# A change to a kernel

A Trainium2 kernel in raw Bass for eight cores. Each change is traced through the code before it is run; then its result is given, and at the end why.

## The inputs

From the reference program:

~~~python
D_MODEL = 1024
BATCH = 4
SEQ = 4096
DEPTH = 1
DEC_BATCH = 16
DEC_SEQ = 32
PAST_LEN = 1024
CHUNK = 64
N_HEADS = 16
N_KV_HEADS = 2
HEAD_DIM = 64
Q_PER_KV = N_HEADS // N_KV_HEADS
WINDOW = 128
WINDOW_CHUNKS = WINDOW // CHUNK
D_POOL = D_MODEL // 2
N_POOL_GROUPS = 4
POOL_GROUP = D_POOL // N_POOL_GROUPS
POOL_WINDOWS = (2, 4, 8, 16)
POOL_HIST = max(POOL_WINDOWS) - 1
D_Q = N_HEADS * HEAD_DIM
D_KV = N_KV_HEADS * HEAD_DIM
D_IN = D_POOL + D_Q + 2 * D_KV + 2 * D_MODEL
SPLITS = (D_POOL, D_POOL + D_Q, D_POOL + D_Q + D_KV, D_POOL + D_Q + 2 * D_KV, D_POOL + D_Q + 2 * D_KV + D_MODEL)
D_FF = 2816
EPS = 1e-6
kernel_name = "streaming_pool_swa_hybrid_step"
def setup_inputs(seed: int = 0) -> dict:
    key = jax.random.key(seed)
    ks = jax.random.split(key, 32)
    nrm = lambda i, shape, s: jax.random.normal(ks[i], shape, jnp.float32) * s
    gain = lambda i, shape: 1.0 + 0.05 * jax.random.normal(ks[i], shape, jnp.float32)
    L = DEPTH
    return {
        "x_prompt": nrm(0, (BATCH, SEQ, D_MODEL), 1.0),
        "x_sample": nrm(1, (DEC_BATCH, DEC_SEQ, D_MODEL), 1.0),
        "state_pool": nrm(2, (L, DEC_BATCH, POOL_HIST, D_POOL), 1.0),
        "cache_k": nrm(3, (L, DEC_BATCH, WINDOW, N_KV_HEADS, HEAD_DIM), 1.0),
        "cache_v": nrm(4, (L, DEC_BATCH, WINDOW, N_KV_HEADS, HEAD_DIM), 1.0),
        "norm_ffn1": gain(5, (L, D_MODEL)),
        "ffn1_w_in": nrm(6, (L, D_MODEL, 2 * D_FF), D_MODEL ** -0.5),
        "ffn1_w_out": nrm(7, (L, D_FF, D_MODEL), D_FF ** -0.5),
        "norm_mix": gain(8, (L, D_MODEL)),
        "w_in": nrm(9, (L, D_MODEL, D_IN), D_MODEL ** -0.5),
        "b_gate": nrm(10, (L, 2, D_MODEL), 0.1),
        "pool_w": nrm(11, (L, N_POOL_GROUPS, POOL_GROUP, POOL_GROUP), POOL_GROUP ** -0.5),
        "pool_b": nrm(12, (L, N_POOL_GROUPS, POOL_GROUP), 0.02),
        "pool_scale": gain(13, (L, D_POOL)),
        "q_norm": gain(14, (L, HEAD_DIM)),
        "k_norm": gain(15, (L, HEAD_DIM)),
        "sinks": nrm(16, (L, N_HEADS), 0.5),
        "w_pool_proj": nrm(17, (L, D_POOL, D_MODEL), D_POOL ** -0.5),
        "w_attn_proj": nrm(18, (L, D_Q, D_MODEL), D_Q ** -0.5),
        "w_out": nrm(19, (L, D_MODEL, D_MODEL), D_MODEL ** -0.5),
        "norm_ffn2": gain(20, (L, D_MODEL)),
        "ffn2_w_in": nrm(21, (L, D_MODEL, 2 * D_FF), D_MODEL ** -0.5),
        "ffn2_w_out": nrm(22, (L, D_FF, D_MODEL), D_FF ** -0.5),
    }
~~~

## The kernel

This version passes the check below. Parts that the changes do not touch are left out, as marked.

~~~python
import numpy as np
import concourse.bass as bass
import concourse.mybir as mybir
from concourse.bass_utils import run_bass_kernel_spmd
F32 = mybir.dt.float32
BF16 = mybir.dt.bfloat16
AF = mybir.ActivationFunctionType
ALU = mybir.AluOpType
D = 1024
KC = 8
DFF = 2816
NJ = 22
DIN = 3840
EPS = 1e-6
NG = 5
GW = 448
TOK = NG * GW
HALO = 128
MAIN = 2048
TM = TOK - HALO
NCH = TOK // 64
NSLOT = 7
BM = 22
BA = 29
BB = 37
BO = 45
BF2 = 49
NA = 71
QUARTERS = [list(range(0, 5)), list(range(5, 10)), list(range(10, 16)), list(range(16, 22))]
HEAD = {1: 5, 2: 2}
NCOL = 160
C_GQ, C_GK, C_BGA, C_BGB, C_PSC, C_PB, C_SINK, C_MASK, C_ZERO, C_EPS, C_INV, C_G1, C_G2, C_G3 = \
    0, 1, 2, 10, 18, 22, 26, 38, 39, 40, 44, 108, 116, 124
C0 = [GW * g for g in range(NG)]
MC0 = [HALO] + C0[1:]
MN = [GW - HALO] + [GW] * (NG - 1)
LOC = [HALO] + [0] * (NG - 1)
class Signal:
    def __init__(self, nc, name, counted, step=1):
        self.sem = nc.alloc_semaphore(name)
        self.name, self.step, self.count = name, step, 0
        self.now = {}
        self.values = counted.get(name)
        counted[name] = self.now
    def __call__(self, *event):
        assert event not in self.now, (self.name, event)
        self.count += self.step
        self.now[event] = self.count
        return self.sem, self.step
    def value(self, event):
        if self.values is None:
            return 1
        if not event:
            return max(self.values.values())
        return self.values[event]
class Engine:
    def __init__(self, engine):
        self.engine = engine
        self.met = {}
    def wait_ge(self, signal, *event):
        v = signal.value(event)
        if self.met.get(signal.name, 0) < v:
            self.engine.wait_ge(signal.sem, v)
            self.met[signal.name] = v
def ffn_steps(f):
    for qi, js in enumerate(QUARTERS):
        head = js[:HEAD[f]] if qi == 0 else []
        for g in range(NG):
            for j in head:
                yield "gu", qi, j, g
        for j in js[len(head):]:
            for g in range(NG):
                yield "gu", qi, j, g
        for g in range(NG):
            for m in range(KC):
                yield "op", qi, g, m
def mixer_steps():
    for g in range(NG):
        if g < NG - 1:
            seq = ["k", "v0", "u3", "q0", "v1", "q1", "u2", "q2y3", "q3", "u1", "q4y2", "q5", "u0", "q6y1", "q7y0"]
        else:
            seq = ["k", "v0", "u3", "v1", "q0", "u2", "q1y3", "u1", "q2y2", "u0", "q3y1", "q4y0", "q5", "q6", "q7"]
        for s in seq:
            y = (g - 1, int(s[3])) if len(s) > 2 and g else None
            yield s[0], g, int(s[1:2] or 0), y
UNITS = [("m", pc) for pc in range(2, NCH - 1)] + [("s", s) for s in range(2)]
NU = len(UNITS)
def program(counted):
    nc = bass.Bass("TRN2", target_bir_lowering=False)
    def din(name, shape):
        return nc.dram_tensor(name, list(shape), F32, kind="ExternalInput").ap()
    def dout(name, shape):
        return nc.dram_tensor(name, list(shape), F32, kind="ExternalOutput").ap()
# ... lines 94 to 114 left out
    xsp = nc.dram_tensor("xsp", [128, NG, KC, GW], F32, kind="Internal").ap()
    base = ((nc.sbuf_base + 63) // 64) * 64
    def at(name, shape, dt, off):
        esz = 4 if dt == F32 else 2
        n = esz
        for s in shape[1:]:
            n *= s
        assert off % 4 == 0 and off + n <= nc.sbuf_top, (name, off, n, nc.sbuf_top)
        return nc.alloc_sbuf_tensor_at(name, list(shape), dt, offset=off), off + ((n + 31) // 32) * 32
    def many(name, count, shape, dt, off):
        out = []
        for i in range(count):
            t, off = at("%s%d" % (name, i), shape, dt, off)
            out.append(t)
        return out, off
# ... lines 130 to 136 left out
    cv_, cur = at("colv", [128, NCOL], F32, cur)
    esk, cur = at("esk", [128, 12], F32, cur)
    bsc, cur = at("bsc", [128, 4], F32, cur)
    hbg, cur = at("hbg", [128, 16], F32, cur)
    dn, cur = at("dn", [128, 8], F32, cur)
    scr = cur
    NSQ = 4
# ... lines 144 to 146 left out
    m0 = cur
    sqa, e = at("sqa", [128, GW], F32, scr + NSQ * GW * 2)
    sqb, e = at("sqb", [128, GW], BF16, e)
    assert e <= scr + (NSQ + 3) * GW * 2
    PT, e = many("PT", 2, [128, 3, 512], BF16, scr)
    yt, e = at("yt", [128, 4, 128], BF16, e)
    tg, e = at("tg", [128, GW], F32, e)
    assert e <= m0
    tb, e = many("tb", 2, [128, GW], F32, scr)
    pb_, e = many("pb", 2, [128, GW], F32, e)
    assert e <= m0
    Abuf, e = at("Abuf", [128, 6, TOK], BF16, m0)
    Wo, e = many("Wo", 2, [128, 6, D], BF16, e)
    sqx, e = many("sqx", 8, [128, GW], BF16, e)
    qT, e = at("qT", [128, 8, TM], BF16, m0)
    mt_off = e
    x4 = x_off + 4 * KC * GW * 4
    mT = [None]
    for g in range(1, NG):
        t, e = at("mT%d" % g, [128, KC, GW], BF16, e)
        mT.append(t)
    ub, e = many("ub", 2, [128, 4, 16 + GW], F32, mt_off)
    SS, e = many("S", 4, [128, 16 + GW], F32, e)
    ktm, e = many("ktm", 2, [128, GW], BF16, e)
    vtm, e = many("vtm", 2, [128, 4, 128], BF16, e)
    kT, e = at("kT", [128, 2, NCH, 2, 64], BF16, x_off)
    Vb, e = at("Vb", [128, NCH, 2, 2, 65], BF16, e)
    ya, e = at("ya", [128, 4, TM], BF16, e)
    kfp, e = at("kfp", [128, 128], F32, e)
    kfs, e = at("kfs", [128, 64], F32, e)
    vfp, e = at("vfp", [128, 128], F32, e)
    vfs, e = at("vfs", [64, 128], F32, e)
    assert e <= x4
    ksT, e = at("ksT", [128, 2, 2, 2, 2, 64], BF16, x4)
    Vs, e = at("Vs", [128, 2, 2, 2, 2, 65], BF16, e)
    Vn, e = at("Vn", [64, 2, 2, 2, 65], BF16, e)
    kns, e = at("kns", [128, 2, 2, 2, 32], BF16, e)
    usT, e = at("usT", [128, 4, 96], F32, e)
    Su, e = many("Su", 2, [128, 96], F32, e)
    mT[0], e = at("mT0", [128, KC, GW - HALO], BF16, e)
    assert e <= ring_off
    ps = nc.alloc_psum_tensor("ps", [128, 8, 512], F32)
    psb = ps.bitcast(BF16)
    def signal(name, step=1):
        return Signal(nc, name, counted, step)
    GU = signal("gate_up")
    OP = signal("out_proj")
    ST = signal("norm_stat")
    PJ = signal("projection")
    QS = signal("qk_stat")
    YM = signal("pool_map")
    SC = signal("scores")
    PV = signal("attended")
    TR = signal("turned")
    GA = signal("gate_a")
    PA = signal("proj_a")
    GB = signal("gate_b")
    PB = signal("proj_b")
    MO = signal("mixer_out")
    ES = signal("sink_exp")
    SI = signal("silu")
    SQ = signal("square")
    LN = signal("norm_ln")
    RS = signal("norm_rstd")
    QQ = signal("qk_square")
    QL = signal("qk_ln")
    QR = signal("qk_rstd")
    EX = signal("exps")
    TG = signal("tanh_a")
    TB = signal("tanh_b")
    CO = signal("consts")
    MU = signal("gated")
    RE = signal("residual")
    HN = signal("normed")
    KN = signal("k_normed")
    VC = signal("v_copied")
    UC = signal("u_copied")
    YS = signal("pooled")
    YD = signal("pool_mapped")
    QN = signal("q_normed")
    DA = signal("denominator")
    DR = signal("reciprocal")
    YT = signal("weighted")
    QC = signal("q_replaced")
    MT = signal("mixed_a")
    PD = signal("gated_b")
    MA = signal("mixed")
    XO = signal("mixer_residual")
    KZ = signal("kv_cleared")
    KO = signal("kv_ones")
    SZ = signal("sample_cleared")
    SO = signal("sample_ones")
    UH = signal("u_halo")
    UA = signal("u_added")
    UD = signal("u_window")
    US = signal("u_sample")
    SA = signal("sample_added")
    SD = signal("sample_window")
    SS3 = signal("squares_summed")
    KP = signal("sample_keys")
    COL = signal("colv_in", 16)
    XIN = [[signal("x_in%d%d" % (g, hf), 16) for hf in range(2)] for g in range(NG)]
    RING = [signal("ring%d" % i, 16) for i in range(NSLOT)]
    WO = [signal("wo%d" % i, 16) for i in range(2)]
    IDN = signal("ident_in", 16)
    PWI = signal("pw_in", 16)
    XSP = [signal("x_spill%d" % g, 16) for g in range(NG)]
    XRE = [signal("x_back%d" % g, 16) for g in range(NG)]
    KSP = [signal("k_spread%d" % g, 16) for g in range(NG)]
    VSP = [signal("v_spread%d" % g, 16) for g in range(NG)]
    VNI = signal("v_new", 16)
    USI = signal("u_state", 16)
    CKI = signal("cache_in", 16)
    OUT = signal("outputs", 16)
    def slot(i):
        return ring[:, 2048 * (i % NSLOT):2048 * (i % NSLOT) + 2048]
    def wblk(i, na=8):
        return slot(i).rearrange("p (a b) -> p a b", a=na)
# ... lines 265 to 269 left out
        for kind, qi, a, b in ffn_steps(f):
# ... lines 271 to 279 left out
    for kind, g, i, y in list(mixer_steps()) + [("", NG, 0, (NG - 1, c)) for c in (3, 2, 1, 0)]:
# ... lines 281 to 295 left out
    def qk_done(s):
        return (KN, s[1]) if s[0] == "k" else (QN, s[1], s[2])
    def pe_program():
# ... lines 299 to 358 left out
        def qk_stat(s):
            n = GW if s[0] == "k" else MN[s[1]]
            x = qk_at[s]
            pe.wait_ge(QQ, *s)
            if x >= 2:
                pe.wait_ge(QL, *qk_steps[x - 2])
            else:
                pe.wait_ge(LN, 2, NG - 1)
            T.matmul(ps[:, 6 + x % 2, 0:n], lhsT=cb[:, 1, :], rhs=sqt[x % NSQ][:, 0:n], start=True,
                     stop=True).then_inc(*QS(*s))
        def pool_map(g, c):
            n = MN[g]
            bk = mix_bank["y", g, c]
            pe.wait_ge(PWI, "pw")
            pe.wait_ge(YS, g, c)
            if g == NG - 1:
                pe.wait_ge(YS, "sample", c, 1)
            if mix_empties["y", g, c]:
                pe.wait_ge(*mix_empties["y", g, c])
            T.matmul(ps[:, bk, 0:n], lhsT=Wpw[:, c, :], rhs=ya[:, c, MC0[g] - HALO:MC0[g] - HALO + n], start=True,
                     stop=True).then_inc(*YM(g, c))
        pe.wait_ge(RE, 1, 3, NG - 1, KC - 1)
        for x, (kind, g, i, y) in enumerate(mixer_steps()):
            if y:
                pool_map(*y)
            pe.wait_ge(HN, 2, g, KC - 1)
            bk = mix_bank[kind, g, i]
            if (kind, i) != ("v", 1) and mix_empties[kind, g, i]:
# ... lines 387 to 394 left out
            elif kind == "v":
                for t in (2 * i, 2 * i + 1):
                    t0 = C0[g] + 128 * t
                    M = 128 if t < 3 else 64
# ... lines 399 to 408 left out
            if x == 0:
                for kc in (6, 7):
                    stat(2, NG - 1, kc)
            if x and main_steps[x - 1] in qk_at:
                qk_stat(main_steps[x - 1])
        qk_stat(main_steps[-1])
        for c in (3, 2, 1, 0):
            pool_map(NG - 1, c)
        def scores(u):
            kind, x = UNITS[u]
            if u:
                pe.wait_ge(EX, u - 1)
            else:
                pe.wait_ge(QN, NG - 1, 7)
                pe.wait_ge(YD, NG - 1, 0)
                pe.wait_ge(QL, "q", NG - 1, 7)
            if kind == "m":
                pe.wait_ge(KSP[x // 7])
                for i in range(3):
                    for h in range(2):
                        mm = T.matmul(ps[:, i, 256 * h:256 * h + 256],
                                      lhsT=kT[:, h, x - 2 + i, :, :].rearrange("p a b -> p (a b)"),
                                      rhs=qT[:, 4 * h:4 * h + 4, 64 * x - HALO:64 * x - HALO + 64], start=True, stop=True)
                mm.then_inc(*SC(u))
            else:
                tm = TM - 64 + 32 * x
                pe.wait_ge(CKI)
                pe.wait_ge(KP)
                for i in range(2):
                    for h in range(2):
                        T.matmul(ps[:, 0, 256 * i + 128 * h:256 * i + 128 * h + 128],
                                 lhsT=ksT[:, x, h, i, :, :].rearrange("p a b -> p (a b)"),
                                 rhs=qT[:, 4 * h:4 * h + 4, tm:tm + 32], start=True, stop=True)
                for h in range(2):
                    mm = T.matmul(ps[0:64, 1, 128 * h:128 * h + 128], lhsT=kns[:, x, h, :, :].rearrange("p a b -> p (a b)"),
                                  rhs=qT[:, 4 * h:4 * h + 4, tm:tm + 32], start=True, stop=True)
                mm.then_inc(*SC(u))
        def attend(u):
            kind, x = UNITS[u]
            pt = PT[u % 2]
            pe.wait_ge(EX, u)
            if kind == "m":
                pe.wait_ge(VSP[(x - 2) // 7])
                pe.wait_ge(VSP[x // 7])
            else:
                pe.wait_ge(VNI)
            pe.wait_ge(KO)
            pe.wait_ge(SO)
            for h in range(2):
                if u:
                    pe.wait_ge(YT, u - 1, h)
                for b2 in range(2 if kind == "m" else 1):
                    o = ps[:, 3 + h, 130 * b2:130 * b2 + 130]
                    if kind == "m":
                        for i in range(3):
                            mm = T.matmul(o, lhsT=pt[:, i, 256 * h + 128 * b2:256 * h + 128 * b2 + 128],
                                          rhs=Vb[:, x - 2 + i, h, :, :].rearrange("k p e -> k (p e)"),
                                          start=(i == 0), stop=(i == 2))
                    else:
                        for i in range(2):
                            T.matmul(o, lhsT=pt[:, 0, 256 * i + 128 * h:256 * i + 128 * h + 128],
                                     rhs=Vs[:, x, i, h, :, :].rearrange("k p e -> k (p e)"), start=(i == 0), stop=False)
                        mm = T.matmul(o, lhsT=pt[0:64, 1, 128 * h:128 * h + 128],
                                      rhs=Vn[:, x, h, :, :].rearrange("k p e -> k (p e)"), start=False, stop=True)
                mm.then_inc(*PV(u, h))
        def turn(u):
            nb_ = 4 if UNITS[u][0] == "m" else 2
            pe.wait_ge(IDN, "ident")
            pe.wait_ge(YT, u, 1)
            if u:
                pe.wait_ge(QC, u - 1)
            for b in range(nb_):
                mm = T.transpose(out=psb[:, 5, 128 * b:128 * b + 128], in_=yt[:, b, :], identity=cb[:, 2, :])
            mm.then_inc(*TR(u))
        for it in range(40):
            c, g = it // NG, it % NG
            w = wblk(BA + c, 16)
            n = MN[g]
            if it < NU:
                scores(it)
            pe.wait_ge(RING[(BA + c) % NSLOT], "w", BA + c)
            if it:
                pe.wait_ge(TG, it - 1)
            for kc in range(KC):
                mm = T.matmul(ps[:, 6, 0:n], lhsT=w[:, kc, :], rhs=hT[:, kc, MC0[g]:MC0[g] + n], start=(kc == 0),
                              stop=(kc == KC - 1))
            mm.then_inc(*GA(it))
            if 0 <= it - 2 < NU:
                turn(it - 2)
            if 0 <= it - 1 < NU:
                attend(it - 1)
            if it:
                pe.wait_ge(MT, it - 1)
            pe.wait_ge(YD, g, 0)
            for x in range(4):
                mm = T.matmul(ps[:, 7, 0:n], lhsT=w[:, 8 + x, :], rhs=ya[:, x, MC0[g] - HALO:MC0[g] - HALO + n],
                              start=(x == 0), stop=(x == 3))
            mm.then_inc(*PA(it))
        for k in range(40):
            c, g = k // NG, k % NG
            w = wblk(BB + c, 16)
            n = MN[g]
            bg = 2 * (k % 4)
            pe.wait_ge(RING[(BB + c) % NSLOT], "w", BB + c)
            if k >= 4:
                pe.wait_ge(TB, k - 4)
            else:
                pe.wait_ge(MT, 39)
                pe.wait_ge(QC, NU - 1)
            for kc in range(KC):
                mm = T.matmul(ps[:, bg, 0:n], lhsT=w[:, kc, :], rhs=hT[:, kc, MC0[g]:MC0[g] + n], start=(kc == 0),
                              stop=(kc == KC - 1))
            mm.then_inc(*GB(k))
            if k >= 4:
                pe.wait_ge(PD, k - 4)
            for x in range(8):
                mm = T.matmul(ps[:, bg + 1, 0:n], lhsT=w[:, 8 + x, :], rhs=qT[:, x, MC0[g] - HALO:MC0[g] - HALO + n],
                              start=(x == 0), stop=(x == 7))
            mm.then_inc(*PB(k))
        for x in range(8 * NG):
            g, m = x // 8, x % 8
            n = MN[g]
# ... lines 531 to 546 left out
    def act_program():
        S, act = nc.scalar, Engine(nc.scalar)
# ... lines 549 to 602 left out
        act.wait_ge(COL, "colv")
        S.activation(out=esk[:], in_=cv_[:, C_SINK:C_SINK + 12], func=AF.Exp).then_inc(*ES("sinks"))
        for kc in range(KC):
            square(1, 0, kc)
# ... lines 607 to 609 left out
        def qk_rstd(s):
            x = qk_at[s]
            n = GW if s[0] == "k" else MN[s[1]]
            t = rst[x % 2]
            act.wait_ge(QS, *s)
            if x >= 2:
                act.wait_ge(*qk_done(qk_steps[x - 2]))
            else:
                act.wait_ge(HN, 2, NG - 1, KC - 1)
            S.activation(out=t[:, 0:n], in_=ps[:, 6 + x % 2, 0:n], func=AF.Ln,
                         bias=cv_[:, C_EPS:C_EPS + 1]).then_inc(*QL(*s))
            act.wait_ge(QL, *s)
            S.activation(out=t[:, 0:n], in_=t[:, 0:n], func=AF.Exp, scale=-0.5).then_inc(*QR(*s))
        for x, s in enumerate(main_steps):
            if s in qk_at:
# ... lines 625 to 629 left out
                else:
                    act.wait_ge(ST, 2, NG - 1, KC - 1)
                S.activation(out=sqt[i % NSQ][:, 0:n], in_=ps[:, mix_bank[s], 0:n], func=AF.Square).then_inc(*QQ(*s))
            if x and main_steps[x - 1] in qk_at:
                qk_rstd(main_steps[x - 1])
        qk_rstd(main_steps[-1])
        act.wait_ge(QN, NG - 1, 7)
        for it in range(40):
            if it < NU:
                kind, x = UNITS[it]
                pt = PT[it % 2]
                act.wait_ge(SC, it)
                if it >= 2:
                    act.wait_ge(PV, it - 2, 1)
                if kind == "m":
                    nh = max(0, 4 - x)
                    for a, z, col in ((0, nh, C_MASK), (nh, 3, C_ZERO)):
                        if z > a:
                            ex = S.activation(out=pt[:, a:z, :], in_=ps[:, a:z, :], func=AF.Exp, scale=0.125,
                                              bias=cv_[:, col:col + 1])
                    ex.then_inc(*EX(it))
                else:
                    S.activation(out=pt[:, 0, :], in_=ps[:, 0, :], func=AF.Exp, scale=0.125, bias=cv_[:, C_ZERO:C_ZERO + 1])
                    S.activation(out=pt[0:64, 1, 0:256], in_=ps[0:64, 1, 0:256], func=AF.Exp, scale=0.125,
                                 bias=cv_[0:64, C_ZERO:C_ZERO + 1]).then_inc(*EX(it))
            c, g = it // NG, it % NG
            n = MN[g]
            act.wait_ge(GA, it)
            act.wait_ge(CO, "gate bias")
            if it:
                act.wait_ge(MT, it - 1)
            S.activation(out=tg[:, 0:n], in_=ps[:, 6, 0:n], func=AF.Tanh, scale=0.5, bias=hbg[:, c:c + 1]).then_inc(*TG(it))
        act.wait_ge(MT, 39)
        for k in range(40):
            c, g = k // NG, k % NG
            n = MN[g]
            act.wait_ge(GB, k)
            if k >= 2:
                act.wait_ge(PD, k - 2)
            S.activation(out=tb[k % 2][:, 0:n], in_=ps[:, 2 * (k % 4), 0:n], func=AF.Tanh, scale=0.5,
                         bias=hbg[:, 8 + c:9 + c]).then_inc(*TB(k))
        for x in range(8 * NG):
            square(3, x // 8, x % 8)
# ... lines 673 to 677 left out
    def dve_program():
        V, dve = nc.vector, Engine(nc.vector)
# ... lines 680 to 684 left out
        dve.wait_ge(COL, "colv")
        V.tensor_tensor(out=bsc[:], in0=cv_[:, C_PB:C_PB + 4], in1=cv_[:, C_PSC:C_PSC + 4], op=ALU.mult).then_inc(*CO("pool bias"))
        V.tensor_scalar(out=hbg[:], in0=cv_[:, C_BGA:C_BGA + 16], scalar1=0.5, scalar2=None, op0=ALU.mult).then_inc(*CO("gate bias"))
        def normed(k, g, kc):
            lo, n, gcol = (LOC[g], MN[g], C_G3) if k == 3 else (0, GW, C_G1 if k == 1 else C_G2)
            dve.wait_ge(RS, k, g)
            if k == 1:
                dve.wait_ge(XIN[g][kc // 4], "x")
            V.scalar_tensor_tensor(
                out=hT[:, kc, C0[g] + lo:C0[g] + lo + n], in0=X[g][:, kc, lo:lo + n],
                scalar=cv_[:, gcol + kc:gcol + kc + 1], in1=rst[norm_at[k, g] % 2][:, 0:n], op0=ALU.mult,
                op1=ALU.mult).then_inc(*HN(k, g, kc))
# ... lines 697 to 733 left out
        def qk_normed(s):
            kind, g, i = s
            bk = mix_bank[s]
            rd = rst[qk_at[s] % 2]
            dve.wait_ge(QR, *s)
            if kind == "q":
                V.scalar_tensor_tensor(out=qT[:, i, MC0[g] - HALO:MC0[g] - HALO + MN[g]], in0=ps[:, bk, 0:MN[g]],
                                       scalar=cv_[:, C_GQ:C_GQ + 1], in1=rd[:, 0:MN[g]], op0=ALU.mult,
                                       op1=ALU.mult).then_inc(*QN(g, i))
                return
            if g >= 2:
                dve.wait_ge(KSP[g - 2])
            kn = V.scalar_tensor_tensor(out=ktm[g % 2][:], in0=ps[:, bk, 0:GW], scalar=cv_[:, C_GK:C_GK + 1],
                                        in1=rd[:, 0:GW], op0=ALU.mult, op1=ALU.mult)
            if g == NG - 1:
                dve.wait_ge(XSP[3], "x")
                V.scalar_tensor_tensor(out=kfp[:], in0=ps[:, bk, 256:384], scalar=cv_[:, C_GK:C_GK + 1],
                                       in1=rd[:, 256:384], op0=ALU.mult, op1=ALU.mult)
                kn = V.scalar_tensor_tensor(out=kfs[:], in0=ps[:, bk, 384:448], scalar=cv_[:, C_GK:C_GK + 1],
                                            in1=rd[:, 384:448], op0=ALU.mult, op1=ALU.mult)
            kn.then_inc(*KN(g))
        def pooled(g, c):
            b = ub[g % 2]
            nm = MN[g] if g < NG - 1 else GW - 64
            lo = MC0[g] - HALO
            dve.wait_ge(UD, g, c)
            dve.wait_ge(XSP[2], "x")
            dve.wait_ge(XSP[3], "x")
            dve.wait_ge(HN, 2, 3, KC - 1)
            V.scalar_tensor_tensor(out=ya[:, c, lo:lo + nm], in0=window(g, c)[:, 16:16 + nm], scalar=1.0 / 2 ** (c + 1),
                                   in1=b[:, c, 16:16 + nm], op0=ALU.mult, op1=ALU.subtract).then_inc(*YS(g, c))
        def pool_mapped(g, c):
            n, lo = MN[g], MC0[g] - HALO
            dve.wait_ge(YM, g, c)
            V.tensor_scalar(out=ya[:, c, lo:lo + n], in0=ps[:, mix_bank["y", g, c], 0:n],
                            scalar1=cv_[:, C_PSC + c:C_PSC + c + 1], scalar2=bsc[:, c:c + 1], op0=ALU.mult,
                            op1=ALU.add).then_inc(*YD(g, c))
        due = {}
        for x, (kind, g, i, y) in enumerate(mixer_steps()):
# ... lines 773 to 778 left out
            if (kind, i) == ("v", 1):
# ... lines 780 to 782 left out
                if g >= 2:
                    dve.wait_ge(VSP[g - 2])
                V.tensor_copy(out=vt[:, 0:3, :], in_=ps[:, bk, 0:384].rearrange("p (i d) -> p i d", i=3))
                vc = V.tensor_copy(out=vt[0:64, 3, :], in_=ps[0:64, bk, 384:512])
# ... lines 787 to 790 left out
            if kind == "u":
# ... lines 792 to 795 left out
                if g >= 2:
                    dve.wait_ge(YS, g - 2, i)
                    dve.wait_ge(UH, g - 1, i)
                V.tensor_copy(out=ub[g % 2][:, i, d0:d0 + n], in_=ps[:, mix_bank["u", g, i], 0:n]).then_inc(*UC(g, i))
                due[x + 4] = (g, i)
            if x in due:
                pooled(*due.pop(x))
            if x >= 2 and main_steps[x - 2] in qk_at:
                qk_normed(main_steps[x - 2])
        for s in main_steps[-2:]:
            qk_normed(s)
        assert not due
        for c in range(4):
            lo = MC0[NG - 1] - HALO + GW - 64
            dve.wait_ge(SD, c)
            for s in range(2):
                V.scalar_tensor_tensor(out=ya[:, c, lo + 32 * s:lo + 32 * s + 32],
                                       in0=Su[0 if c in (0, 2) else 1][:, 48 * s + 16:48 * s + 48], scalar=1.0 / 2 ** (c + 1),
                                       in1=usT[:, c, 48 * s + 16:48 * s + 48], op0=ALU.mult,
                                       op1=ALU.subtract).then_inc(*YS("sample", c, s))
        for c in (3, 2, 1, 0):
            pool_mapped(NG - 1, c)
        def replaced(u):
            kind, x = UNITS[u]
            nq, tm = (64, 64 * x - HALO) if kind == "m" else (32, TM - 64 + 32 * x)
            dve.wait_ge(TR, u)
            V.tensor_copy(out=qT[:, :, tm:tm + nq],
                          in_=psb[:, 5, 0:8 * nq].rearrange("p (m q) -> p m q", m=8)).then_inc(*QC(u))
        def weighted(u):
            kind, x = UNITS[u]
            nb_, e0 = (2, 0) if kind == "m" else (1, 8)
            k2 = 2 * nb_
            for h in range(2):
                v_ = ps[:, 3 + h, 0:65 * k2].rearrange("p (x e) -> p x e", e=65)
                d_ = dn[:, 4 * h:4 * h + k2]
                dve.wait_ge(ES, "sinks")
                dve.wait_ge(PV, u, h)
                if u:
                    dve.wait_ge(YT, u - 1, h)
                V.tensor_tensor(out=d_.unsqueeze(2), in0=v_[:, :, 64:65],
                                in1=esk[:, e0 + k2 * h:e0 + k2 * h + k2].unsqueeze(2), op=ALU.add).then_inc(*DA(u, h))
                dve.wait_ge(DA, u, h)
                V.reciprocal(out=d_, in_=d_).then_inc(*DR(u, h))
                dve.wait_ge(DR, u, h)
                if u:
                    dve.wait_ge(TR, u - 1)
                V.tensor_tensor(out=yt[:, nb_ * h:nb_ * h + nb_, :].rearrange("p b (x d) -> p (b x) d", d=64),
                                in0=v_[:, :, 0:64], in1=d_.unsqueeze(2).to_broadcast([128, k2, 64]),
                                op=ALU.mult).then_inc(*YT(u, h))
        dve.wait_ge(QS, "q", NG - 1, 7)
        dve.wait_ge(OUT, "pool s")
        for g in (NG - 2, NG - 1):
            dve.wait_ge(KSP[g])
            dve.wait_ge(VSP[g])
        dve.wait_ge(VNI)
        for it in range(40):
            c, g = it // NG, it % NG
            if 0 <= it - 2 < NU:
                replaced(it - 2)
            if 0 <= it - 1 < NU:
                weighted(it - 1)
            dve.wait_ge(PA, it)
            dve.wait_ge(TG, it)
            V.scalar_tensor_tensor(out=mT[g][:, c, :], in0=tg[:, 0:MN[g]], scalar=1.0, in1=ps[:, 7, 0:MN[g]], op0=ALU.add,
                                   op1=ALU.mult).then_inc(*MT(it))
        for k in range(40):
            c, g = k // NG, k % NG
            n = MN[g]
            p = pb_[k % 2][:, 0:n]
            dve.wait_ge(PB, k)
            dve.wait_ge(TB, k)
            if k >= 2:
                dve.wait_ge(MA, k - 2)
            V.scalar_tensor_tensor(out=p, in0=tb[k % 2][:, 0:n], scalar=1.0, in1=ps[:, 2 * (k % 4) + 1, 0:n], op0=ALU.add,
                                   op1=ALU.mult).then_inc(*PD(k))
            dve.wait_ge(PD, k)
            V.tensor_tensor(out=mT[g][:, c, :], in0=p, in1=mT[g][:, c, :], op=ALU.add).then_inc(*MA(k))
        for x in range(8 * NG):
            g, m = x // 8, x % 8
# ... lines 875 to 877 left out
            V.scalar_tensor_tensor(out=xs, in0=ps[:, x % 6, 0:MN[g]], scalar=0.5, in1=xs, op0=ALU.mult,
                                   op1=ALU.add).then_inc(*XO(x))
            if x >= 11:
                dve.wait_ge(XO, x - 11)
                normed(3, (x - 11) // 8, (x - 11) % 8)
        ffn(2)
    def window(g, c):
        pair = 2 * (u_at[g, c] % 2)
        return SS[pair] if c in (0, 2) else SS[pair + 1]
    u_at = {s: n for n, s in enumerate((g, i) for k, g, i in main_steps if k == "u")}
    u_steps = list(u_at)
    def pool_program():
        G, pool = nc.gpsimd, Engine(nc.gpsimd)
        def load(i):
            n = 1536 if BA <= i < BB else 2048
            G.dma_start(out=slot(i)[:, 0:n], in_=wst[i, :, 0:n]).then_inc(*RING[i % NSLOT]("w", i))
        def load_wo(f, qi):
            js = QUARTERS[qi]
            nh = (len(js) + 1) // 2
            src = wo1 if f == 1 else wo2
            for x, (a, z) in enumerate(((0, nh), (nh, len(js)))):
                G.dma_start(out=Wo[qi % 2][:, a:z, :], in_=src[:, js[0] + a:js[0] + z, :],
                            max_dma_last_dim=8192).then_inc(*WO[qi % 2](f, qi, x))
# ... lines 901 to 928 left out
        def windows(src, s0, s1, c, n, added, *key):
            z = G.tensor_tensor(out=s0[:, 1:n], in0=src[:, c, 1:n], in1=src[:, c, 0:n - 1], op=ALU.add)
            for lvl in range(1, c + 1):
                z.then_inc(*added(*key, lvl))
                pool.wait_ge(added, *key, lvl)
                a, b = (s0, s1) if lvl % 2 else (s1, s0)
                w = 2 ** lvl
                z = G.tensor_tensor(out=b[:, 2 * w - 1:n], in0=a[:, 2 * w - 1:n], in1=a[:, w - 1:n - w], op=ALU.add)
            return z
        for kind, g, i in main_steps:
# ... lines 939 to 958 left out
            if kind == "u":
# ... lines 960 to 964 left out
                if g:
                    pn = MN[g - 1]
                    G.tensor_copy(out=b[:, i, 0:16], in_=ub[1 - g % 2][:, i, pn:pn + 16]).then_inc(*UH(g, i))
                    pool.wait_ge(UH, g, i)
                if x >= 2:
                    pool.wait_ge(YS, *u_steps[x - 2])
                z = windows(b, s0, s1, i, 16 + nm, UA, g, i)
                if g == 0:
# ... lines 973 to 978 left out
                if g == NG - 1:
                    o = 16 + nm
                    pool.wait_ge(USI)
                    for s in range(2):
                        G.tensor_copy(out=usT[:, i, 48 * s + 16:48 * s + 48],
                                      in_=b[:, i, o + 32 * s:o + 32 * s + 32]).then_inc(*US(i, s))
            if g == NG - 1:
                for b in {("v", 1): [0], ("u", 0): [1, 2], ("q", 1): [3], ("q", 3): [4], ("q", 5): [5], ("q", 7): [6]}.get((kind, i), []):
                    pool.wait_ge(PJ, kind, g, i)
                    load(BA + b)
                if (kind, i) == ("q", 5):
                    pool.wait_ge(US)
                    for c in range(4):
                        if c:
                            pool.wait_ge(YS, "sample", c - 1, 1)
                        windows(usT, Su[0], Su[1], c, 96, SA, c).then_inc(*SD(c))
        pool.wait_ge(KSP[NG - 1])
        for s in range(2):
            for p in range(2):
                G.tensor_copy(out=kns[64 * p:64 * p + 64, s, :, p, :],
                              in_=kT[64 * p:64 * p + 64, :, NCH - 1, p, 32 * s:32 * s + 32]).then_inc(*KP(s, p))
                pool.wait_ge(KP, s, p)
        for c in range(8):
            pool.wait_ge(PA, 5 * c + 4)
            load(BA + c + NSLOT)
        for c in range(8):
            pool.wait_ge(PB, 5 * c + 4)
            load(BB + c + NSLOT)
        for x in range(8 * NG):
            g, kc = x // 8, x % 8
# ... lines 1009 to 1021 left out
            G.tensor_tensor(out=(sqb if kc == KC - 1 else sqa)[:, 0:n], in0=(sqt[0] if kc == 1 else sqa)[:, 0:n],
                            in1=sqt[kc % NSQ][:, 0:n], op=ALU.add).then_inc(*SS3(g, kc))
        pool.wait_ge(MO, 8 * NG - 1)
        for i in range(4):
            load(BO + i + NSLOT)
        ffn(2)
    def sp_program():
        Q, sp = nc.sync, Engine(nc.sync)
        Q.dma_start(out=cv_[:], in_=colv).then_inc(*COL("colv"))
        for g in range(NG):
            for hf in range(2):
                Q.dma_start(out=X[g][:, 4 * hf:4 * hf + 4, :], in_=xin[:, g, 4 * hf:4 * hf + 4, :]).then_inc(*XIN[g][hf]("x"))
        Q.dma_start(out=o_kc_s, in_=ck).then_inc(*OUT("kc"))
        Q.dma_start(out=o_vc_s, in_=cv).then_inc(*OUT("vc"))
        for g in range(NG):
            sp.wait_ge(RE, 1, 3, g, KC - 1)
            Q.dma_start(out=xsp[:, g, :, :], in_=X[g][:]).then_inc(*XSP[g]("x"))
        for kind, g, i in main_steps:
            if kind == "k":
# ... lines 1041 to 1047 left out
                for h in range(2):
                    for p in range(2):
                        Q.dma_start(out=kT[64 * p:64 * p + 64, h, ch0:ch0 + 7, p, :],
                                    in_=ktm[g % 2][64 * h:64 * h + 64, :].rearrange("p (c q) -> p c q", q=64)).then_inc(*KSP[g](h, p))
                if g == NG - 1:
                    Q.dma_start(out=o_k_p, in_=kfp[:]).then_inc(*OUT("k"))
                    Q.dma_start(out=o_kn_s, in_=kfs[:]).then_inc(*OUT("kn"))
            if (kind, i) == ("v", 1):
                vt = vtm[g % 2]
                sp.wait_ge(VC, g)
                if g == NG - 1:
                    Q.dma_start(out=o_v_p, in_=vfp[:]).then_inc(*OUT("v"))
                    Q.dma_start(out=o_vn_s, in_=vfs[:]).then_inc(*OUT("vn"))
                    sp.wait_ge(SO)
                    for s in range(2):
                        for p in range(2):
                            Q.dma_start(out=Vn[32 * p:32 * p + 32, s, :, p, 0:64],
                                        in_=vt[32 * s:32 * s + 32, 3, :].rearrange("q (h d) -> q h d", h=2)).then_inc(*VNI(s, p))
                sp.wait_ge(KO)
                for c2 in range(2):
                    ni = 4 if (c2 == 0 and g < NG - 1) else 3
                    if g == NG - 1 and c2 == 0:
                        ni = 3
                    for p in range(2):
                        for h in range(2):
                            Q.dma_start(out=Vb[64 * p:64 * p + 64, ch0 + c2:ch0 + c2 + 2 * ni - 1:2, h, p, 0:64],
                                        in_=vt[64 * c2:64 * c2 + 64, 0:ni, 64 * h:64 * h + 64]).then_inc(*VSP[g](c2, p, h))
            if (kind, g, i) == ("q", NG - 1, 5):
                o = 16 + GW - 64
                b = ub[(NG - 1) % 2]
                sp.wait_ge(UC, NG - 1, 0)
                sp.wait_ge(UH, NG - 1, 0)
                Q.dma_start(out=o_pool_p, in_=b[:, :, o - 16:o]).then_inc(*OUT("pool p"))
                Q.dma_start(out=o_pool_s, in_=b[:, :, o:o + 64]).then_inc(*OUT("pool s"))
        sp.wait_ge(PA, 39)
        sp.wait_ge(OUT, "pool s")
        for g in range(4):
            sp.wait_ge(XSP[g], "x")
            Q.dma_start(out=X[g][:], in_=xsp[:, g, :, :]).then_inc(*XRE[g]("x"))
        sp.wait_ge(MO, 7)
        sp.wait_ge(XSP[NG - 1], "x")
        Q.dma_start(out=X[NG - 1][:], in_=xsp[:, NG - 1, :, :]).then_inc(*XRE[NG - 1]("x"))
        for g in range(NG):
            step = 2 if g == NG - 1 else 4
            for m in range(step - 1, KC, step):
                a = m - step + 1
                sp.wait_ge(RE, 2, 3, g, m)
                Q.dma_start(out=y_out[:, g, a:m + 1, LOC[g]:LOC[g] + MN[g]],
                            in_=X[g][:, a:m + 1, LOC[g]:LOC[g] + MN[g]]).then_inc(*OUT("y", g, m))
        sp.wait_ge(OUT)
        Q.nop()
    pe_program()
# ... lines 1100 to 1104 left out
def build():
    counted = {}
    program(counted)
    return program(counted)
_NC_CACHE = {}
# ... lines 1110 to 1114 left out
    def kblk(a):
        k = a.shape[0] // 128
        return a.reshape(k, 128, a.shape[1]).transpose(1, 0, 2)
# ... lines 1118 to 1145 left out
    sp = f(inputs["state_pool"])[0]
# ... lines 1147 to 1198 left out
def assemble(results, n_cores=8):
    B = n_cores // 2
# ... lines 1201 to 1224 left out
def kernel(**inputs):
    if "nc" not in _NC_CACHE:
        _NC_CACHE["nc"] = build()
    nc = _NC_CACHE["nc"]
    maps = make_core_inputs(inputs)
    res = run_bass_kernel_spmd(nc, maps, core_ids=list(range(8)))
    return assemble(res.results)
~~~

## The check

Each version is built for the chip and then run in the instruction-level simulator with its race detector on. The run must end, and the outputs must be finite and agree with the reference within bounds. A version can fail by a data race, a semaphore race, a deadlock, NaN or inf, wrong values, a read of memory that it has not written, or a refusal by the build. The simulator fills memory that was never written with NaN and refuses most reads of bytes that still belong to an earlier tile. The race detector takes semaphore waits and drains, with what follows from them, as order. Queue order serves between TensorE's matmuls and transposes, except in the row-tile case below; on another engine it does not order a compute instruction's write after an earlier compute instruction's read, whatever the distance. It also counts as data races, when nothing orders them, two engines on one PSUM bank and 32-partition quadrant, reads included; two matmuls from different row tiles of one tiling mode into one bank and quadrant; and two Pool instructions in which different Q7 cores both read or both write the same 16 partitions, the cores being counted from each operand's start partition. A wait on an engine's compute instruction covers its earlier compute instructions. Most reads of SBUF or PSUM bytes last written under another tensor's name are refused, padding included.

## Change 1, to the kernel above

~~~diff
--- before.py
+++ after.py
@@ -83,6 +83,9 @@
         for s in seq:
             y = (g - 1, int(s[3])) if len(s) > 2 and g else None
             yield s[0], g, int(s[1:2] or 0), y
+GATES = [(0, 0), (0, 1), (1, 0), (1, 1), (2, 0), (2, 1), (0, 2), (0, 3), (0, 4), (1, 2), (1, 3), (1, 4),
+         (2, 2), (2, 3), (2, 4)] + [(c, g) for c in range(3, 8) for g in range(NG)]
+AHEAD = 3
 UNITS = [("m", pc) for pc in range(2, NCH - 1)] + [("s", s) for s in range(2)]
 NU = len(UNITS)
 def program(counted):
@@ -150,7 +153,7 @@
     assert e <= scr + (NSQ + 3) * GW * 2
     PT, e = many("PT", 2, [128, 3, 512], BF16, scr)
     yt, e = at("yt", [128, 4, 128], BF16, e)
-    tg, e = at("tg", [128, GW], F32, e)
+    tg0, e = at("tg0", [128, GW], F32, e)
     assert e <= m0
     tb, e = many("tb", 2, [128, GW], F32, scr)
     pb_, e = many("pb", 2, [128, GW], F32, e)
@@ -165,7 +168,10 @@
     for g in range(1, NG):
         t, e = at("mT%d" % g, [128, KC, GW], BF16, e)
         mT.append(t)
-    ub, e = many("ub", 2, [128, 4, 16 + GW], F32, mt_off)
+    mix_end = e
+    ub1, e = at("ub1", [128, 4, 16 + GW], F32, mt_off)
+    ub0, e = at("ub0", [128, 4, 16 + GW], F32, e)
+    ub = [ub0, ub1]
     SS, e = many("S", 4, [128, 16 + GW], F32, e)
     ktm, e = many("ktm", 2, [128, GW], BF16, e)
     vtm, e = many("vtm", 2, [128, 4, 128], BF16, e)
@@ -177,14 +183,16 @@
     vfp, e = at("vfp", [128, 128], F32, e)
     vfs, e = at("vfs", [64, 128], F32, e)
     assert e <= x4
-    ksT, e = at("ksT", [128, 2, 2, 2, 2, 64], BF16, x4)
+    ksT, e = at("ksT", [128, 2, 2, 2, 2, 64], BF16, e)
     Vs, e = at("Vs", [128, 2, 2, 2, 2, 65], BF16, e)
     Vn, e = at("Vn", [64, 2, 2, 2, 65], BF16, e)
     kns, e = at("kns", [128, 2, 2, 2, 32], BF16, e)
     usT, e = at("usT", [128, 4, 96], F32, e)
-    Su, e = many("Su", 2, [128, 96], F32, e)
     mT[0], e = at("mT0", [128, KC, GW - HALO], BF16, e)
+    tg1, e = at("tg1", [128, GW], F32, e)
     assert e <= ring_off
+    tg = [tg1, tg0]
+    Su, e = many("Su", 4, [128, 96], F32, mix_end)
     ps = nc.alloc_psum_tensor("ps", [128, 8, 512], F32)
     psb = ps.bitcast(BF16)
     def signal(name, step=1):
@@ -412,8 +420,6 @@
             if x and main_steps[x - 1] in qk_at:
                 qk_stat(main_steps[x - 1])
         qk_stat(main_steps[-1])
-        for c in (3, 2, 1, 0):
-            pool_map(NG - 1, c)
         def scores(u):
             kind, x = UNITS[u]
             if u:
@@ -480,23 +486,25 @@
             for b in range(nb_):
                 mm = T.transpose(out=psb[:, 5, 128 * b:128 * b + 128], in_=yt[:, b, :], identity=cb[:, 2, :])
             mm.then_inc(*TR(u))
-        for it in range(40):
-            c, g = it // NG, it % NG
+        for it, (c, g) in enumerate(GATES):
             w = wblk(BA + c, 16)
             n = MN[g]
-            if it < NU:
-                scores(it)
+            u = it - AHEAD
+            if 0 <= u < NU:
+                scores(u)
             pe.wait_ge(RING[(BA + c) % NSLOT], "w", BA + c)
             if it:
                 pe.wait_ge(TG, it - 1)
+            else:
+                pe.wait_ge(QL, "q", NG - 1, 7)
             for kc in range(KC):
                 mm = T.matmul(ps[:, 6, 0:n], lhsT=w[:, kc, :], rhs=hT[:, kc, MC0[g]:MC0[g] + n], start=(kc == 0),
                               stop=(kc == KC - 1))
             mm.then_inc(*GA(it))
-            if 0 <= it - 2 < NU:
-                turn(it - 2)
-            if 0 <= it - 1 < NU:
-                attend(it - 1)
+            if 0 <= u - 2 < NU:
+                turn(u - 2)
+            if 0 <= u - 1 < NU:
+                attend(u - 1)
             if it:
                 pe.wait_ge(MT, it - 1)
             pe.wait_ge(YD, g, 0)
@@ -504,6 +512,9 @@
                 mm = T.matmul(ps[:, 7, 0:n], lhsT=w[:, 8 + x, :], rhs=ya[:, x, MC0[g] - HALO:MC0[g] - HALO + n],
                               start=(x == 0), stop=(x == 3))
             mm.then_inc(*PA(it))
+            if it == 1:
+                for c in (3, 2, 1, 0):
+                    pool_map(NG - 1, c)
         for k in range(40):
             c, g = k // NG, k % NG
             w = wblk(BB + c, 16)
@@ -512,15 +523,23 @@
             pe.wait_ge(RING[(BB + c) % NSLOT], "w", BB + c)
             if k >= 4:
                 pe.wait_ge(TB, k - 4)
+            elif k == 0:
+                pe.wait_ge(EX, NU - 1)
+            elif k == 1:
+                pe.wait_ge(YT, NU - 1, 1)
+            elif k == 2:
+                pe.wait_ge(QC, NU - 1)
             else:
                 pe.wait_ge(MT, 39)
-                pe.wait_ge(QC, NU - 1)
             for kc in range(KC):
                 mm = T.matmul(ps[:, bg, 0:n], lhsT=w[:, kc, :], rhs=hT[:, kc, MC0[g]:MC0[g] + n], start=(kc == 0),
                               stop=(kc == KC - 1))
             mm.then_inc(*GB(k))
             if k >= 4:
                 pe.wait_ge(PD, k - 4)
+            else:
+                pe.wait_ge(QC, NU - 1)
+                pe.wait_ge(YT, NU - 1, 1)
             for x in range(8):
                 mm = T.matmul(ps[:, bg + 1, 0:n], lhsT=w[:, 8 + x, :], rhs=qT[:, x, MC0[g] - HALO:MC0[g] - HALO + n],
                               start=(x == 0), stop=(x == 7))
@@ -633,32 +652,36 @@
             if x and main_steps[x - 1] in qk_at:
                 qk_rstd(main_steps[x - 1])
         qk_rstd(main_steps[-1])
-        act.wait_ge(QN, NG - 1, 7)
-        for it in range(40):
-            if it < NU:
-                kind, x = UNITS[it]
-                pt = PT[it % 2]
-                act.wait_ge(SC, it)
-                if it >= 2:
-                    act.wait_ge(PV, it - 2, 1)
+        for it, (c, g) in enumerate(GATES):
+            u = it - AHEAD
+            if 0 <= u < NU:
+                kind, x = UNITS[u]
+                pt = PT[u % 2]
+                act.wait_ge(QN, NG - 1, 7)
+                act.wait_ge(SC, u)
+                if u >= 2:
+                    act.wait_ge(PV, u - 2, 1)
                 if kind == "m":
                     nh = max(0, 4 - x)
                     for a, z, col in ((0, nh, C_MASK), (nh, 3, C_ZERO)):
                         if z > a:
                             ex = S.activation(out=pt[:, a:z, :], in_=ps[:, a:z, :], func=AF.Exp, scale=0.125,
                                               bias=cv_[:, col:col + 1])
-                    ex.then_inc(*EX(it))
+                    ex.then_inc(*EX(u))
                 else:
                     S.activation(out=pt[:, 0, :], in_=ps[:, 0, :], func=AF.Exp, scale=0.125, bias=cv_[:, C_ZERO:C_ZERO + 1])
                     S.activation(out=pt[0:64, 1, 0:256], in_=ps[0:64, 1, 0:256], func=AF.Exp, scale=0.125,
-                                 bias=cv_[0:64, C_ZERO:C_ZERO + 1]).then_inc(*EX(it))
-            c, g = it // NG, it % NG
+                                 bias=cv_[0:64, C_ZERO:C_ZERO + 1]).then_inc(*EX(u))
             n = MN[g]
             act.wait_ge(GA, it)
             act.wait_ge(CO, "gate bias")
+            act.wait_ge(XSP[NG - 1], "x")
+            act.wait_ge(HN, 2, NG - 1, KC - 1)
             if it:
-                act.wait_ge(MT, it - 1)
-            S.activation(out=tg[:, 0:n], in_=ps[:, 6, 0:n], func=AF.Tanh, scale=0.5, bias=hbg[:, c:c + 1]).then_inc(*TG(it))
+                act.wait_ge(QN, NG - 1, 7)
+            if it >= 2:
+                act.wait_ge(MT, it - 2)
+            S.activation(out=tg[it % 2][:, 0:n], in_=ps[:, 6, 0:n], func=AF.Tanh, scale=0.5, bias=hbg[:, c:c + 1]).then_inc(*TG(it))
         act.wait_ge(MT, 39)
         for k in range(40):
             c, g = k // NG, k % NG
@@ -762,6 +785,14 @@
             dve.wait_ge(HN, 2, 3, KC - 1)
             V.scalar_tensor_tensor(out=ya[:, c, lo:lo + nm], in0=window(g, c)[:, 16:16 + nm], scalar=1.0 / 2 ** (c + 1),
                                    in1=b[:, c, 16:16 + nm], op0=ALU.mult, op1=ALU.subtract).then_inc(*YS(g, c))
+        def sample_pooled(c):
+            lo = MC0[NG - 1] - HALO + GW - 64
+            dve.wait_ge(SD, c)
+            for s in range(2):
+                V.scalar_tensor_tensor(out=ya[:, c, lo + 32 * s:lo + 32 * s + 32],
+                                       in0=sample_window(c)[:, 48 * s + 16:48 * s + 48], scalar=1.0 / 2 ** (c + 1),
+                                       in1=usT[:, c, 48 * s + 16:48 * s + 48], op0=ALU.mult,
+                                       op1=ALU.subtract).then_inc(*YS("sample", c, s))
         def pool_mapped(g, c):
             n, lo = MN[g], MC0[g] - HALO
             dve.wait_ge(YM, g, c)
@@ -805,16 +836,8 @@
         for s in main_steps[-2:]:
             qk_normed(s)
         assert not due
-        for c in range(4):
-            lo = MC0[NG - 1] - HALO + GW - 64
-            dve.wait_ge(SD, c)
-            for s in range(2):
-                V.scalar_tensor_tensor(out=ya[:, c, lo + 32 * s:lo + 32 * s + 32],
-                                       in0=Su[0 if c in (0, 2) else 1][:, 48 * s + 16:48 * s + 48], scalar=1.0 / 2 ** (c + 1),
-                                       in1=usT[:, c, 48 * s + 16:48 * s + 48], op0=ALU.mult,
-                                       op1=ALU.subtract).then_inc(*YS("sample", c, s))
         for c in (3, 2, 1, 0):
-            pool_mapped(NG - 1, c)
+            sample_pooled(c)
         def replaced(u):
             kind, x = UNITS[u]
             nq, tm = (64, 64 * x - HALO) if kind == "m" else (32, TM - 64 + 32 * x)
@@ -843,21 +866,28 @@
                                 in0=v_[:, :, 0:64], in1=d_.unsqueeze(2).to_broadcast([128, k2, 64]),
                                 op=ALU.mult).then_inc(*YT(u, h))
         dve.wait_ge(QS, "q", NG - 1, 7)
-        dve.wait_ge(OUT, "pool s")
-        for g in (NG - 2, NG - 1):
-            dve.wait_ge(KSP[g])
-            dve.wait_ge(VSP[g])
-        dve.wait_ge(VNI)
-        for it in range(40):
-            c, g = it // NG, it % NG
-            if 0 <= it - 2 < NU:
-                replaced(it - 2)
-            if 0 <= it - 1 < NU:
-                weighted(it - 1)
+        dve.wait_ge(XSP[NG - 1], "x")
+        dve.wait_ge(UH, NG - 1, 0)
+        for it, (c, g) in enumerate(GATES):
+            u = it - AHEAD
+            if 0 <= u - 2 < NU:
+                replaced(u - 2)
+            if 0 <= u - 1 < NU:
+                weighted(u - 1)
+            if g == 2:
+                dve.wait_ge(US, 0, 1)
+                dve.wait_ge(OUT, "pool s")
+                for x in (NG - 2, NG - 1):
+                    dve.wait_ge(KSP[x])
+                    dve.wait_ge(VSP[x])
+                dve.wait_ge(VNI)
             dve.wait_ge(PA, it)
             dve.wait_ge(TG, it)
-            V.scalar_tensor_tensor(out=mT[g][:, c, :], in0=tg[:, 0:MN[g]], scalar=1.0, in1=ps[:, 7, 0:MN[g]], op0=ALU.add,
+            V.scalar_tensor_tensor(out=mT[g][:, c, :], in0=tg[it % 2][:, 0:MN[g]], scalar=1.0, in1=ps[:, 7, 0:MN[g]], op0=ALU.add,
                                    op1=ALU.mult).then_inc(*MT(it))
+            if it == 1:
+                for c in (3, 2, 1, 0):
+                    pool_mapped(NG - 1, c)
         for k in range(40):
             c, g = k // NG, k % NG
             n = MN[g]
@@ -884,6 +914,9 @@
     def window(g, c):
         pair = 2 * (u_at[g, c] % 2)
         return SS[pair] if c in (0, 2) else SS[pair + 1]
+    def sample_window(c):
+        pair = 2 * (u_at[NG - 1, c] % 2)
+        return Su[pair] if c in (0, 2) else Su[pair + 1]
     u_at = {s: n for n, s in enumerate((g, i) for k, g, i in main_steps if k == "u")}
     u_steps = list(u_at)
     def pool_program():
@@ -982,16 +1015,14 @@
                     for s in range(2):
                         G.tensor_copy(out=usT[:, i, 48 * s + 16:48 * s + 48],
                                       in_=b[:, i, o + 32 * s:o + 32 * s + 32]).then_inc(*US(i, s))
+                    pool.wait_ge(US, i, 1)
+                    if i < 2:
+                        pool.wait_ge(YS, "sample", i + 2, 1)
+                    windows(usT, Su[2 * (x % 2)], Su[2 * (x % 2) + 1], i, 96, SA, i).then_inc(*SD(i))
             if g == NG - 1:
                 for b in {("v", 1): [0], ("u", 0): [1, 2], ("q", 1): [3], ("q", 3): [4], ("q", 5): [5], ("q", 7): [6]}.get((kind, i), []):
                     pool.wait_ge(PJ, kind, g, i)
                     load(BA + b)
-                if (kind, i) == ("q", 5):
-                    pool.wait_ge(US)
-                    for c in range(4):
-                        if c:
-                            pool.wait_ge(YS, "sample", c - 1, 1)
-                        windows(usT, Su[0], Su[1], c, 96, SA, c).then_inc(*SD(c))
         pool.wait_ge(KSP[NG - 1])
         for s in range(2):
             for p in range(2):
@@ -999,7 +1030,7 @@
                               in_=kT[64 * p:64 * p + 64, :, NCH - 1, p, 32 * s:32 * s + 32]).then_inc(*KP(s, p))
                 pool.wait_ge(KP, s, p)
         for c in range(8):
-            pool.wait_ge(PA, 5 * c + 4)
+            pool.wait_ge(PA, GATES.index((c, NG - 1)))
             load(BA + c + NSLOT)
         for c in range(8):
             pool.wait_ge(PB, 5 * c + 4)
@@ -1080,6 +1111,7 @@
                 Q.dma_start(out=o_pool_p, in_=b[:, :, o - 16:o]).then_inc(*OUT("pool p"))
                 Q.dma_start(out=o_pool_s, in_=b[:, :, o:o + 64]).then_inc(*OUT("pool s"))
         sp.wait_ge(PA, 39)
+        sp.wait_ge(MT, 39)
         sp.wait_ge(OUT, "pool s")
         for g in range(4):
             sp.wait_ge(XSP[g], "x")
~~~

### Trace

1. The hunks in order.
 - `GATES` (40 pairs) and `AHEAD = 3` are added.
 - `tg` becomes `tg0` in scr; later `tg = [tg1, tg0]`.
 - `ub1` is placed at `mt_off`, `ub0` after it; `mix_end` records the end of mT4.
 - `ksT` starts after `vfs` instead of at `x4`; `tg1` goes after mT0; `Su` grows to four and moves to `mix_end`.
 - PE: `pool_map(4, c)` moves behind gate 1; scores, turn and attend shift by `AHEAD`; a QL wait at gate 0; new waits for gate-b steps 0 to 3.
 - ACT: exps shift, tanh uses two buffers, with new XSP, HN and QN waits.
 - DVE: `sample_pooled` after the main loop in order 3, 2, 1, 0; `pool_mapped(4, c)` behind gate 1; spread waits move to `g == 2`.
 - `sample_window` is added.
 - Pool: sample windows move from step ("q", 5) into each u step of group 4, with waits on US and YS; PA index from `GATES`.
 - SP: a wait on MT 39.

2. Space below `ring_off`. kT 17920, Vb 18208, ya 16896, kfp 512, kfs 256, vfp 512, vfs 512 give 54816, below x4 = 57344. ksT 2048 gives 56864, Vs 2080 gives 58944, Vn 1056 gives 60000, kns 512 gives 60512, usT 1536 gives 62048, mT0 5120 gives 67168, tg1 1792 gives 68960. Five X tiles hold 71680, so if the ring follows X the assert holds with room. Above m0: qT 33792 and four mT tiles of 7168 put `mix_end` at m0+62464, and Su ends at m0+64000, 1536 bytes higher than the old maximum. The total below m0 cannot be formed, because the allocations of hT, sqt, rst and others are left out.

3. Does the new `ub` order collide with early mT writes? ub1 is bytes 0..7424 from `mt_off`, ub0 7424..14848, SS up to 22272. mT1 is 0..7168, so it lies in ub1 only. Gates 0 to 5 use g in (0, 1). The last users of ub1 are group 3's windows, `pooled(3, c)` and the copies UH(4, i) that take the history. DVE waits `dve.wait_ge(UH, NG - 1, 0)`, the last of those copies on Pool, and `YM(3, c)` was waited for, which follows `YS(3, c)` through PE. The mT1 write is ordered. mT2 first comes at gate 6, with `g == 2`, behind US(0, 1), the "pool s" output and the spreads. Closed.

4. Does `tg1` overlap live X[4] bytes? It lies at 67168..68960 inside X[4] (57344..71680). ACT waits for `XSP[NG - 1]` and `HN, 2, NG - 1, KC - 1` before tanh 0, so the spill and the normalising reads are over. Reuse of a buffer waits `MT, it - 2`. Closed.
 ksT now occupies 54816..56864, in X[3], and Vs straddles X[3] and X[4]. The clearing instructions and their waits are in the left-out part of `pool_program`; nothing is concluded from them.

5. Gate-b start. Step 0 uses banks 0 and 1 behind EX, QC and YT of the last unit; step 1 uses bank 2 after YT, and bank 3 after YT and QC; step 2 uses bank 4 behind QC, bank 5 also behind QC; step 3 uses 6 and 7 behind MT 39. Bank 2's last reader is a main unit's exp, earlier than the last EX. Bank 4's last reader is `weighted`, covered by YT, which precedes QC on DVE. Closed.

6. Sample windows on Pool. Group 4's order from `mixer_steps` is k, v0, u3, v1, q0, u2, q1, u1, q2, u0, q3, q4, q5, q6, q7. `u_at` for group 4 is u3 = 16, u2 = 17, u1 = 18, u0 = 19. The call uses `Su[2 * (x % 2)]`: pairs 0, 1, 0, 1, and `sample_window` picks the same pairs if the left-out `x` is `u_at`, as `u_steps[x - 2]` indicates. Reuse is guarded by
 `if i < 2: pool.wait_ge(YS, "sample", i + 2, 1)`.
 At u1 Pool therefore waits for `YS("sample", 3, 1)`; at u0 for `YS("sample", 2, 1)`.

7. Does DVE deliver that event while Pool stands at u1? The only producer is `sample_pooled`, a new name, so no unchanged unseen line calls it. Its one call is `for c in (3, 2, 1, 0): sample_pooled(c)`, placed after the whole mixer loop, after `for s in main_steps[-2:]: qk_normed(s)` and `assert not due`. YS has 20 events from `pooled` (five groups by four), so ("sample", 3, 0) carries value 21 and ("sample", 3, 1) value 22. Pool's wait at u1 is for YS at 22 and cannot be met by an earlier count.

8. Can DVE finish the loop first? `due[x + 4] = (g, i)` schedules `pooled(4, 0)` four steps after u0. Within the group u0 is index 9, so it runs at index 13, step q6, inside the loop, as `assert not due` requires. `pooled` begins with `dve.wait_ge(UD, g, c)`, here UD(4, 0). UD is the u-window's completion, and `pooled` reads `window(4, 0)`. The exact increment line is left out, but the window is made by `z = windows(b, s0, s1, i, 16 + nm, UA, g, i)` under `if kind == "u"` at (4, 0). Pool traverses `main_steps` in order, and u1 comes before u0.
 - Pool at u1: issues the main window of (4, 1), copies usT, then waits for YS 22. It never reaches u0.
 - DVE: passes `pooled(4, 3)`, `pooled(4, 2)` and `pooled(4, 1)`, if PE and Pool let it get that far, but stops no later than q6 on UD(4, 0).
 - YS stands at 19 or less, since `pooled(4, 0)` itself is the twentieth.
 Each waits for the other.

9. Could anything break this cycle? Pool is a single instruction stream, and a wait blocks whatever follows it; the Trainium skill's overview says each engine has its own stream and program counter, synchronised only through semaphores. In the old code the sample windows came at ("q", 5), after u0, so UD(4, 0) was already issued before Pool waited on YS "sample". The new placement removes that. The first two u steps, u3 and u2, have no such wait (`i < 2` is false), so the stop comes at the third.

10. The rest. GATES lists every (c, g) once, and `GATES.index((c, NG - 1))` gives 8, 11, 14, 19 and on, each the last gate of its block. Gate 0 on PE reaches `YD(0, 0)` without group 4's pooling, so the reordering of `pool_map` behind gate 1 is sound in itself, but its YS "sample" waits are never reached with a value.

11. Weighing. The cycle between Pool at u1 (YS 22) and DVE at `pooled(4, 0)` (UD) holds on every schedule. The space sum and the ksT clears rest on unseen lines and are only possible faults. The forecast is a deadlock in the mixer's group 4.

Verdict before the run: it deadlocks (chance of passing: 3 in 100).

### Result

The version deadlocked.

~~~text
DeadlockException: Deadlock detected!
simulate(): machine quiescent with 5 timeline(s) still parked — deadlock:
  Core 0: DVE waits for PL, PL waits for DVE.
  Core 0: DVE is stuck at I-12419 (EventSemaphore, just before kernel.py:786): u_window (Sem149) is 19 and must be >= 20. PL I-14577 (TensorTensor, kernel.py:963) would add 1, but comes 7 instructions after I-14570, where PL is stuck.
  Core 0: PL is stuck at I-14570 (EventSemaphore, just before kernel.py:963): pooled (Sem132) is 19 and must be >= 22. DVE I-12420 (TensorScalarPtr, kernel.py:786) would add 1, but comes 1 instruction after I-12419, where DVE is stuck; 8 more instructions would add to it.
  Core 0: ACT is stuck at I-10472 (EventSemaphore, just before kernel.py:638): q_normed (Sem134) is 36 and must be >= 37. DVE I-12422 (TensorScalarPtr, kernel.py:763) would add 1, but comes 3 instructions after I-12419, where DVE is stuck; 3 more instructions would add to it.
  Core 0: PE is stuck at I-4166 (EventSemaphore, just before kernel.py:501): qk_ln (Sem120) is 43 and must be >= 45. ACT I-10473 (Activation, kernel.py:638) would add 1, but comes 1 instruction after I-10472, where ACT is stuck; 1 more instruction would add to it.
  Core 0: SP is stuck at I-14903 (EventSemaphore, just before kernel.py:1111): u_halo (Sem147) is 15 and must be >= 16. PL I-14575 (TensorCopy, kernel.py:1000) would add 1, but comes 5 instructions after I-14570, where PL is stuck.
~~~

## Trying a fix

Steps 6 to 8 found this cycle: PL's wait for pooled, 19 against 22, is Pool at u1 wanting YS("sample", 3, 1). DVE's wait for u_window, 19 against 20, is UD(4, 0). The repair must issue sample 3 before DVE's wait, hence inside the mixer loop.

~~~diff
--- before.py
+++ after.py
@@ -831,5 +831,8 @@
                 due[x + 4] = (g, i)
             if x in due:
-                pooled(*due.pop(x))
+                pg, pc = due.pop(x)
+                pooled(pg, pc)
+                if pg == NG - 1:
+                    sample_pooled(pc)
             if x >= 2 and main_steps[x - 2] in qk_at:
                 qk_normed(main_steps[x - 2])
@@ -837,6 +840,4 @@
             qk_normed(s)
         assert not due
-        for c in (3, 2, 1, 0):
-            sample_pooled(c)
         def replaced(u):
             kind, x = UNITS[u]
~~~

DVE now handles samples 3 and 2 at steps q1 and u0, needing only Pool's work at u3 and u2. Sample 3 reaches YS 19 and sample 2 reaches 22, so Pool passes u1 and u0; UD(4, 0) follows. Waits are by event, so their counts adjust. The new risk is DVE depending earlier on USI. The moved ksT and Vs clears rest on unseen lines and may hide a race. The cycle itself should be gone. Chance of passing: 68 in 100.

The patched version passed the check.

The pass confirms that the cycle is gone and that no layout race shows in this check; the patched version was not run on a chip. The patch cures the fault. It gives up only the single sample block after DVE's loop, and DVE now needs Pool's `USI` wait met by q1. "The repair must issue sample 3 before DVE's wait" is too strong: deferring Pool's sample windows past u0's main window would also break the cycle.

## Why change 1 failed

The deciding rule, from the code: a wait blocks everything later on its own engine stream, so two streams must not each wait for something behind the other's wait. The earlier kernel had the same kind of YS wait, but placed after u0, so UD(4, 0) was already issued. A chip would hang too: the waits are real instructions, and the Trainium skill's page on debugging hangs lists unsatisfiable semaphore waits as a cause.

The trace in hindsight. Steps 6 to 8 decided it, and they hold.

Step 10 is false where it says gate 0 "reaches `YD(0, 0)` without group 4's pooling". Gate 0 first waits for QL("q", 4, 7), value 45 (5 k plus 40 q). ACT reaches that only after QN events that DVE issues behind `pooled(4, 0)`; PE was parked at `qk_ln` 43.

Step 4 left the clears of ksT and Vs open because their lines are left out, step 2 left the space below m0 open, and steps 6 and 8 inferred Pool's `x` and the UD increment. The message confirms UD comes from Pool's later window. The patched version leaves the buffer layout alone and passed, so the layout doubts hold no failure in this check.

To carry over. When a change moves work earlier on one engine and adds a wait for another engine's result, list what that engine must pass before producing it, and check that none of it sits behind the new wait.
